# A change to a kernel

A Trainium2 kernel in Tile. Each change is traced through the code before it is run; then its result is given, and at the end why.

## The inputs

From the reference program:

~~~python
D_MODEL = 1024
BATCH = 1
SEQ = 256
DEPTH = 2
CONV_WIDTH = 512
CONV_A_K = 3
N_HEADS = 8
HEAD_DIM = 64
ATTN_WIDTH = N_HEADS * HEAD_DIM
ROT_DIM = HEAD_DIM // 4
ROPE_THETA = 500000.0
MOBA_BLOCK = 256
MOBA_TOPK = 3
Q_CHUNK = 64
LRU_WIDTH = 512
LRU_BLOCKS = 8
LRU_BLOCK_DIM = LRU_WIDTH // LRU_BLOCKS
CONV_C_K = 4
LRU_C = 8.0
N_BRANCHES = 3
IN_COLS = 3 * CONV_WIDTH + 3 * ATTN_WIDTH + 2 * LRU_WIDTH + N_BRANCHES * D_MODEL
D_FF = 2816
N_EXPERTS = 8
TOP_K = 2
EXPERT_FF = 3584
EPS = 1e-6
NEG = -1e30
kernel_name = "hybrid_gated_conv_moba_rglru_moe"
_drawn_inputs = setup_inputs
def setup_inputs(seed: int = 0) -> dict:
    key = jax.random.key(seed)
    ks = iter(jax.random.split(key, 32))
    L = DEPTH
    n_dense = (DEPTH + 1) // 2
    n_moe = DEPTH // 2
    def nrm(shape, fan_in):
        return jax.random.normal(next(ks), shape, jnp.float32) * (fan_in ** -0.5)
    def gain(shape):
        return 1.0 + 0.02 * jax.random.normal(next(ks), shape, jnp.float32)
    def bias(shape):
        return 0.02 * jax.random.normal(next(ks), shape, jnp.float32)
    a0 = jax.random.uniform(next(ks), (L, LRU_WIDTH), jnp.float32, 0.9, 0.999)
    return {
        "x": jax.random.normal(next(ks), (BATCH, SEQ, D_MODEL), jnp.float32),
        "norm_mix": gain((L, D_MODEL)),
        "w_in": nrm((L, D_MODEL, IN_COLS), D_MODEL),
        "conv_a_w": nrm((L, CONV_A_K, CONV_WIDTH), CONV_A_K),
        "wo_a": nrm((L, CONV_WIDTH, D_MODEL), CONV_WIDTH),
        "q_norm": gain((L, HEAD_DIM)),
        "k_norm": gain((L, HEAD_DIM)),
        "wo_b": nrm((L, ATTN_WIDTH, D_MODEL), ATTN_WIDTH),
        "conv_c_w": nrm((L, CONV_C_K, LRU_WIDTH), CONV_C_K),
        "conv_c_b": bias((L, LRU_WIDTH)),
        "rg_w_r": nrm((L, LRU_BLOCKS, LRU_BLOCK_DIM, LRU_BLOCK_DIM), LRU_BLOCK_DIM),
        "rg_b_r": bias((L, LRU_WIDTH)),
        "rg_w_i": nrm((L, LRU_BLOCKS, LRU_BLOCK_DIM, LRU_BLOCK_DIM), LRU_BLOCK_DIM),
        "rg_b_i": bias((L, LRU_WIDTH)),
        "rg_lambda": jnp.log(a0 / (1.0 - a0)),
        "wo_c": nrm((L, LRU_WIDTH, D_MODEL), LRU_WIDTH),
        "w_o": nrm((L, D_MODEL, D_MODEL), D_MODEL),
        "norm_ffn": gain((L, D_MODEL)),
        "ffn_w_gate": nrm((n_dense, D_MODEL, D_FF), D_MODEL),
        "ffn_w_up": nrm((n_dense, D_MODEL, D_FF), D_MODEL),
        "ffn_w_down": nrm((n_dense, D_FF, D_MODEL), D_FF),
        "moe_router": nrm((n_moe, D_MODEL, N_EXPERTS), D_MODEL),
        "moe_w_gate": nrm((n_moe, N_EXPERTS, D_MODEL, EXPERT_FF), D_MODEL),
        "moe_w_up": nrm((n_moe, N_EXPERTS, D_MODEL, EXPERT_FF), D_MODEL),
        "moe_w_down": nrm((n_moe, N_EXPERTS, EXPERT_FF, D_MODEL), EXPERT_FF),
    }
def setup_inputs(seed=0):
    import zlib
    import numpy as np
    out = dict(_drawn_inputs(seed))
    spreads = {}
    factors = {'q_norm': 4.356, 'k_norm': 6.474, 'rg_b_r': 8.0, 'rg_b_i': 6.767}
    for name, (base, spread) in spreads.items():
        noise = np.random.default_rng([zlib.crc32(name.encode()), seed]).standard_normal(out[name].shape)
        drawn = base * np.exp(spread * noise) if base else spread * noise
        out[name] = __import__('jax').numpy.asarray(drawn.astype(out[name].dtype))
    for name, factor in factors.items():
        out[name] = (out[name] * factor).astype(out[name].dtype)
    return out
~~~

## The kernel

This version passes the check below.

~~~python
from collections import deque
import numpy as np
import concourse.bass as bass
import concourse.tile as tile
from concourse import mybir
from concourse._compat import with_exitstack
F32 = mybir.dt.float32
FR = mybir.dt.float32r
I32 = mybir.dt.int32
AF = mybir.ActivationFunctionType
OP = mybir.AluOpType
AX = mybir.AxisListType
PSUM = bass.MemoryType.PSUM
P = 128
D = 1024
KT = 8
S = 256
L = 2
NH = 8
NE = 8
F1 = 2816
FT1 = F1 // P
F2 = 3584
NC2 = F2 // 512
EPS = 1e-6
CAP = 128
RAWS = 6
AHEAD = 2
RATE = 1.25
MRATE = 0.34
TURN = 5
K_ID, K_SUT, K_IOTA, K_MASK = 0, 128, 256, 384
K_COS = 640
K_SIN = 896
K_HSEL = 1152
K_TRI = 1154
K_N = 1218
Q_NM = 0
Q_NF = 16
Q_CA = 32
Q_CC = 56
Q_CB = 88
Q_BR = 96
Q_BI = 104
Q_LAM = 112
Q_QK = 120
Q_RT = 128
Q_N = 192
SWAP = list(range(8, 16)) + list(range(8)) + list(range(16, 32))
XA, BA, CA, QQ, KK, VV, XC, GC, GATE = range(9)
def _b(ap, pos, shape):
    return ap.unsqueeze(pos).to_broadcast(shape)
@with_exitstack
def trunk(ctx, tc, xt, cst, par, rgw, w_in, w_br, w_o, f_gu, f_d, m_g, m_u, m_d, out):
    nc = tc.nc
    dve, act, pe = nc.vector, nc.scalar, nc.tensor
    const = ctx.enter_context(tc.tile_pool(name="const", bufs=1))
    state = ctx.enter_context(tc.tile_pool(name="state", bufs=1))
    raws = ctx.enter_context(tc.tile_pool(name="raws", bufs=6))
    parts = ctx.enter_context(tc.tile_pool(name="parts", bufs=3))
    acts = ctx.enter_context(tc.tile_pool(name="acts", bufs=2))
    xs = [state.tile([P, 4, S], F32, tag=f"x{i}", name=f"x{i}") for i in range(2)]
    def xk(k):
        return xs[k // 4][:, k % 4]
    def x2(k):
        return xs[k // 4][:, k % 4:k % 4 + 2]
    par_t = const.tile([P, Q_N], F32, name="par_t")
    cst_t = const.tile([P, K_N], F32, name="cst_t")
    ones = const.tile([P, P], F32, name="ones")
    nc.gpsimd.memset(ones, 1.0)
    act.dma_start(par_t, par)
    for j in range(4):
        nc.sync.dma_start(x2(2 * j), xt[:, 2 * j:2 * j + 2])
    ident = cst_t[:, K_ID:K_ID + P]
    sut = cst_t[:, K_SUT:K_SUT + P]
    iota = cst_t[:, K_IOTA:K_IOTA + P]
    mask = cst_t[:, K_MASK:K_MASK + 256]
    cosT = cst_t[:, K_COS:K_COS + 256]
    sinT = cst_t[:, K_SIN:K_SIN + 256]
    hsel = cst_t[:, K_HSEL:K_HSEL + 2]
    tri = cst_t[:, K_TRI:K_TRI + 64].rearrange("p (a b) -> p a b", a=8)
    router = par_t[:, Q_RT:Q_RT + 64].rearrange("p (k e) -> p k e", k=KT)
    eps_t = const.tile([P, 1], F32, name="eps_t")
    dve.memset(eps_t, EPS)
    act.activation(const.tile([P, 1], F32, name="warm"), eps_t, AF.Square)
    sp2 = const.tile([P, 8], F32, name="sp2")
    sp4 = const.tile([P, 8], F32, name="sp4")
    hb = const.tile([P, 16], F32, name="hb")
    def softplus_consts():
        lam = par_t[:, Q_LAM:Q_LAM + 8]
        dve.tensor_scalar(hb, par_t[:, Q_BR:Q_BR + 16], 0.5, None, OP.mult)
        t = [const.tile([P, 8], F32, name=f"spt{i}") for i in range(5)]
        a, e, s, q, w = t
        dve.tensor_scalar(a, lam, -1.0, None, OP.mult)
        dve.tensor_tensor(a, a, lam, OP.max)
        act.activation(e, a, AF.Exp, scale=-1.0)
        dve.tensor_scalar(s, e, 2.0, None, OP.add)
        dve.reciprocal(s, s)
        dve.tensor_tensor(s, s, e, OP.mult)
        dve.tensor_tensor(q, s, s, OP.mult)
        dve.memset(w, 1.0 / 15)
        for n in (13, 11, 9, 7, 5, 3, 1):
            dve.tensor_tensor(w, w, q, OP.mult)
            dve.tensor_scalar(w, w, 1.0 / n, None, OP.add)
        dve.tensor_tensor(w, w, s, OP.mult)
        dve.tensor_scalar(a, lam, -1.0, 0.0, OP.mult, OP.max)
        dve.tensor_scalar(w, w, 2.0, None, OP.mult)
        dve.tensor_tensor(w, w, a, OP.add)
        dve.tensor_scalar(sp2, w, -2.0, None, OP.mult)
        dve.tensor_scalar(sp4, w, -4.0, None, OP.mult)
    U, H = 1024, 2048
    def load(raw, src, o, n, pieces=1):
        n = min(n - o, H)
        step = n // pieces
        for i in range(0, n, step):
            nc.sync.dma_start(raw[:, i:i + step], src[:, o + i:o + i + step])
        return raw
    def unit():
        return raws.tile([P, H], F32, tag="raw", name="raw")
    def tiles(src, n, new=unit, pieces=1):
        st = {}
        def get(i):
            o = i * U
            if o % H == 0:
                st["raw"] = load(new(), src, o, n, pieces)
            return split(st["raw"], o % H, min(U, n - o))
        return get
    def split(raw, o, n):
        hi = parts.tile([P, U], FR, tag="whi", name="whi")
        lo = parts.tile([P, U], FR, tag="wlo", name="wlo")
        r = raw[:, o:o + n]
        act.copy(hi[:, :n], r)
        dve.tensor_tensor(lo[:, :n], r, hi[:, :n].bitcast(F32), OP.subtract)
        return hi, lo
    def mm3(ps, wh, wl, at, xh, xl, first, last):
        n = len(xh)
        for k in range(n):
            w = wh[:, (at + k) * P:(at + k + 1) * P]
            pe.matmul(ps, w, xh[k], start=first and k == 0, stop=False)
            pe.matmul(ps, w, xl[k], start=False, stop=False)
        for k in range(n):
            pe.matmul(ps, wl[:, (at + k) * P:(at + k + 1) * P], xh[k], start=False, stop=last and k == n - 1)
    def split_act(hi, lo, src, scale=None):
        if scale is None:
            act.copy(hi, src)
            dve.tensor_tensor(lo, src, hi.bitcast(F32), OP.subtract)
        else:
            act.activation(hi, src, AF.Copy, scale=scale)
            dve.scalar_tensor_tensor(lo, src, scale, hi.bitcast(F32), OP.mult, OP.subtract)
    def two(shape, name):
        t = acts.tile([P, 2] + shape[1:], FR, tag="hx", name=name)
        return t[:, 0], t[:, 1]
    psums = []
    def bank(tag, bufs, name):
        return psums[-1].tile([P, 512], F32, tag=tag, bufs=bufs, name=name)
    def bank2(tag, bufs, name):
        return bank(tag, bufs, name).rearrange("p (a b) -> p a b", a=2)
    class Flow:
        def __init__(self):
            self.ahead = deque()
            self.queue = deque()
            self.lag = []
            self.rate, self.due = 1.0, 0.0
        def push(self, *fs):
            self.queue.extend(fs)
        def soon(self, *fs):
            self.lag.extend(fs)
        def settle(self):
            while self.lag:
                lag, self.lag = self.lag, []
                for f in lag:
                    f()
        def flush(self, n=None):
            while self.queue and (n is None or n > 0):
                self.queue.popleft()()
                n = None if n is None else n - 1
        def until(self, mark):
            while mark not in done:
                self.queue.popleft()()
        def step(self, prep, mm):
            self.ahead.append((prep(), mm))
            if len(self.ahead) > AHEAD:
                self.run()
        def run(self):
            w, mm = self.ahead.popleft()
            lag, self.lag = self.lag, []
            mm(w)
            for f in lag:
                f()
            self.due = min(self.due + self.rate, 3.0)
            self.flush(int(self.due))
            self.due -= int(self.due)
        def end(self):
            while self.ahead:
                self.run()
    flow = Flow()
    done = set()
    def blocks(src, nk, xs, evac, pieces=1, single=False):
        st = {}
        get = tiles(src, nk * 512, pieces=pieces)
        def mm(i):
            def f(w):
                xh, xl = ([x[:, k] for k in range(nk)] if not isinstance(x, list) else x for x in xs())
                hi, lo = w
                n = U // (nk * P)
                for b in range(n):
                    blk_ = i * n + b
                    if blk_ % 2 == 0 or single:
                        st["ps"] = bank2("mm", 3, "ps_mm")
                    mm3(st["ps"][:, blk_ % 2], hi, lo, b * nk, xh, xl, True, True)
                    if single:
                        evac(blk_, st["ps"][:, blk_ % 2])
                    elif blk_ % 2 == 1:
                        evac(blk_ // 2, st["ps"])
            return f
        for i in range(nk * 512 // U):
            flow.step(lambda i=i: get(i), mm(i))
    class Norm:
        def __init__(self, col):
            self.g = par_t[:, col:col + KT]
            self.xh, self.xl = two([P, KT, S], "xg")
            self.ps = bank("sm", 3, "ps_st")
        def pair(self, j):
            self.split(j)
            self.square(j)
            if j == 3:
                flow.soon(self.sums, self.finish)
        def split(self, j):
            for k in (2 * j, 2 * j + 1):
                split_act(self.xh[:, k], self.xl[:, k], xk(k), self.g[:, k:k + 1])
        def square(self, j):
            sq = acts.tile([P, 2, S], F32, tag="sq", bufs=2, name="sq")
            act.activation(sq, x2(2 * j), AF.Square)
            if j == 0:
                self.sq = sq
            else:
                dve.tensor_tensor(self.sq, self.sq, sq, OP.add)
        def sums(self):
            for b in range(2):
                pe.matmul(self.ps[:, :S], ones, self.sq[:, b], start=b == 0, stop=b == 1)
        def finish(self):
            rstd = acts.tile([P, S], F32, tag="rstd", name="rstd")
            act.activation(rstd, self.ps[:, :S], AF.Sqrt, bias=eps_t, scale=1.0 / D)
            dve.reciprocal(rstd, rstd)
            self.rstd, self._rb = rstd, _b(rstd, 1, [P, 2, S])
        @property
        def rb(self):
            return self._rb
        def raw_parts(self):
            return self.xh, self.xl
        def parts(self):
            return self.hh, self.hl
        def normed(self):
            def one(j):
                def f():
                    if j == 0:
                        self.hh, self.hl = two([P, KT, S], "xn")
                    t = acts.tile([P, 2, S], F32, tag="sq", bufs=2, name="xr")
                    dve.tensor_tensor(t, x2(2 * j), self.rb, OP.mult)
                    for b in range(2):
                        k = 2 * j + b
                        split_act(self.hh[:, k], self.hl[:, k], t[:, b], self.g[:, k:k + 1])
                return f
            return [one(j) for j in range(4)]
    class Norms:
        def __init__(self, col):
            self.col = col
        def pair(self, j):
            if j == 0:
                self.norm = Norm(self.col)
            self.norm.pair(j)
    def mixer(l, norm, mp):
        def t2(name, bufs=2, dt=F32):
            return mp.tile([P, 2, S], dt, tag=name, bufs=bufs, name=name)
        rg_t = mp.tile([P, 2, 4, P], F32, tag="rg", name="rg")
        flow.push(lambda: nc.sync.dma_start(rg_t, rgw[l]))
        late, lateA = [], []
        xcp = mp.tile([P, 4, S + 3], F32, tag="xcp", name="xcp")
        nc.gpsimd.memset(xcp[:, :, 0:3], 0.0)
        xcv = [t2("xcv") for _ in range(2)]
        gl = [t2("gl") for _ in range(2)]
        ccw = par_t[:, Q_CC + 16 * l:Q_CC + 16 * l + 16].rearrange("p (k b) -> p k b", k=4)
        ccb = par_t[:, Q_CB + 4 * l:Q_CB + 4 * l + 4]
        def ev_xc(j, ps):
            act.copy(xcp[:, 2 * j:2 * j + 2, 3:S + 3], ps)
            def conv():
                for b in range(2):
                    f = 2 * j + b
                    o = xcv[j][:, b]
                    act.activation(o, xcp[:, f, 3:S + 3], AF.Identity, bias=ccb[:, f:f + 1], scale=ccw[:, 3, f:f + 1])
                    for k in range(3):
                        dve.scalar_tensor_tensor(o, xcp[:, f, k:k + S], ccw[:, k, f:f + 1], o, OP.mult, OP.add)
            late.append(conv)
        def ev_gc(j, ps):
            g = gl[j]
            act.copy(g, ps)
            def gelu():
                w = t2("gt", 3)
                act.activation(w, g, AF.Square, scale=0.044715 ** 0.5)
                dve.scalar_tensor_tensor(w, w, 1.0, g, OP.add, OP.mult)
                act.activation(w, w, AF.Tanh, scale=0.7978845608028654)
                dve.scalar_tensor_tensor(g, w, 1.0, g, OP.add, OP.mult)
            late.append(gelu)
        co = {}
        def recur(j):
            st = {}
            def gates():
                z = [bank2("sm", 3, "ps_z") for _ in range(2)]
                tr, ti = t2("l1", 1), t2("l2", 1)
                for i, t in ((0, tr), (1, ti)):
                    for b in range(2):
                        pe.matmul(z[i][:, b], rg_t[:, i, 2 * j + b], xcv[j][:, b], start=True, stop=True)
                    for b in range(2):
                        c = 8 * i + 4 * l + 2 * j + b
                        act.activation(t[:, b], z[i][:, b], AF.Tanh, bias=hb[:, c:c + 1], scale=0.5)
                st.update(tr=tr, ti=ti)
            def decay():
                tr, ti = st["tr"], st["ti"]
                a, w = t2("l3", 1), t2("l4", 1)
                for b in range(2):
                    f = 4 * l + 2 * j + b
                    act.activation(a[:, b], tr[:, b], AF.Exp, bias=sp4[:, f:f + 1], scale=sp4[:, f:f + 1])
                    act.activation(tr[:, b], tr[:, b], AF.Tanh, bias=sp2[:, f:f + 1], scale=sp2[:, f:f + 1])
                dve.scalar_tensor_tensor(w, a, 1.0, tr, OP.add, OP.mult)
                dve.tensor_scalar(w, w, 0.0, None, OP.min)
                dve.tensor_scalar(a, w, 1.0, None, OP.add)
                dve.scalar_tensor_tensor(w, a, 1.0, w, OP.add, OP.mult)
                dve.scalar_tensor_tensor(ti, ti, 1.0, xcv[j], OP.add, OP.mult)
                act.activation(w, w, AF.Sqrt, scale=-1.0)
                st.update(a=a, w=w)
            def scan():
                a, w, ti, tr = st["a"], st["w"], st["ti"], st["tr"]
                dve.tensor_tensor(ti, ti, w, OP.mult)
                for b in range(2):
                    dve.tensor_tensor_scan(tr[:, b], a[:, b], ti[:, b], 0.0, op0=OP.mult, op1=OP.add)
                dve.scalar_tensor_tensor(ti, gl[j], 0.25, tr, OP.mult, OP.mult)
                if j == 0:
                    co["h"] = mp.tile([P, 4, S], FR, tag="brh", bufs=2, name="ch")
                    co["l"] = mp.tile([P, 4, S], FR, tag="brl", bufs=2, name="cl")
                split_act(co["h"][:, 2 * j:2 * j + 2], co["l"][:, 2 * j:2 * j + 2], ti)
                if j == 1:
                    done.add(f"c{l}")
            return [gates, decay, scan]
        cv = {}
        qk = [[None] * 2 for _ in range(2)]
        ps_st = bank("at", 2, "ps_q")
        ps_s = ps_st[:, 0:32].rearrange("p (i t h) -> p i t h", i=2, t=2)
        def ev_qk(i):
            gain = par_t[:, Q_QK + 4 * l + 2 * i:Q_QK + 4 * l + 2 * i + 2]
            def ev(j, ps):
                sh = t2("gt", 3)
                sq = t2("gt", 3)
                r = mp.tile([P, 2, S], F32, tag=f"qk{i}{j}", name=f"qk{i}{j}")
                act.activation(sq, ps, AF.Square)
                dve.stream_shuffle(sh, ps, SWAP)
                dve.scalar_tensor_tensor(r, ps, gain[:, 0:1], _b(cosT, 1, [P, 2, S]), OP.mult, OP.mult)
                def sums():
                    for b in range(2):
                        for tt in range(2):
                            f = 2 * j + b
                            pe.matmul(ps_s[:, i, tt, 2 * f:2 * f + 2], sq[:, b, tt * P:tt * P + P], hsel, start=True, stop=True)
                flow.soon(sums)
                dve.scalar_tensor_tensor(sh, sh, gain[:, 1:2], _b(sinT, 1, [P, 2, S]), OP.mult, OP.mult)
                dve.tensor_tensor(r, r, sh, OP.add)
                qk[i][j] = r
            return ev
        rqk = mp.tile([P, 2, 2, 8], F32, tag="rqk", name="rqk")
        rq = rqk[:, 0]
        def qk_stats():
            act.activation(rqk, ps_s, AF.Sqrt, bias=eps_t)
            dve.reciprocal(rqk, rqk)
            kx = mp.tile([P, 2, 8, 64], F32, tag="xcp", name="kx")
            for t in range(2):
                act.copy(kx[:, t], _b(rqk[:, 1, t], 2, [P, 8, 64]))
            cv["kx"] = kx
        def k_scale(j):
            def f():
                pk = bank2("sm", 3, "ps_k")
                for b in range(2):
                    f_ = 2 * j + b
                    for t in range(2):
                        w = cv["kx"][:, t, 2 * f_:2 * f_ + 2].rearrange("p h d -> p (h d)")
                        pe.matmul(pk[:, b, t * P:t * P + P], w, ident, start=True, stop=True)
                dve.tensor_tensor(qk[1][j], qk[1][j], pk, OP.mult)
            return f
        v = mp.tile([P, 2, 512], F32, tag="v", name="v")
        def values():
            st = {}
            get = tiles(w_in[l, VV], 4096)
            def mm(i):
                def f(w):
                    hi, lo = w
                    if i == 0:
                        st["ps"] = [bank("mm", 3, "ps_v") for _ in range(2)]
                    hh, hl = norm.raw_parts()
                    for t in range(2):
                        ts = slice(t * P, t * P + P)
                        for xs, w in ((hh, hi), (hl, hi), (hh, lo)):
                            for k in (2 * i, 2 * i + 1):
                                o = (k % 2) * 512
                                pe.matmul(st["ps"][t], xs[:, k, ts], w[:, o:o + 512], start=k == 0 and w is hi and xs is hh,
                                          stop=k == KT - 1 and w is lo)
                    if i == 3:
                        ps, rt = bank("sm", 3, "ps_t"), mp.tile([P, 2], F32, tag="rt", name="rt")
                        for t in range(2):
                            pe.matmul(ps[:, t:t + 1], norm.rstd[:, t * P:t * P + P], ident[:, 0:1], start=True, stop=True)
                        dve.tensor_copy(rt, ps[:, 0:2])
                        for t in range(2):
                            act.activation(v[:, t], st["ps"][t], AF.Copy, scale=rt[:, t:t + 1])
                return f
            for i in range(4):
                flow.step(lambda i=i: get(i), mm(i))
        def ev_xa(j, ps):
            if j == 0:
                cv["xa"] = [t2("xa") for _ in range(2)]
                cv["ua"] = mp.tile([P, 4, S + 2], F32, tag="ua", name="ua")
                nc.gpsimd.memset(cv["ua"][:, :, 0:2], 0.0)
                cv["ah"] = mp.tile([P, 4, S], FR, tag="brh", bufs=2, name="ah")
                cv["al"] = mp.tile([P, 4, S], FR, tag="brl", bufs=2, name="al")
            dve.tensor_tensor(cv["xa"][j], ps, norm.rb, OP.mult)
        caw = par_t[:, Q_CA + 12 * l:Q_CA + 12 * l + 12].rearrange("p (k b) -> p k b", k=3)
        def ev_ca(j, ps):
            ua, xa = cv["ua"], cv["xa"]
            dve.tensor_tensor(ua[:, 2 * j:2 * j + 2, 2:S + 2], xa[j], ps, OP.mult)
            def conv():
                for b in range(2):
                    f = 2 * j + b
                    o = xa[j][:, b]
                    act.activation(o, ua[:, f, 2:S + 2], AF.Copy, scale=caw[:, 2, f:f + 1])
                    for k in range(2):
                        dve.scalar_tensor_tensor(o, ua[:, f, k:k + S], caw[:, k, f:f + 1], o, OP.mult, OP.add)
            def out():
                dve.tensor_tensor(xa[j], xa[j], cv["ba", j], OP.mult)
                split_act(cv["ah"][:, 2 * j:2 * j + 2], cv["al"][:, 2 * j:2 * j + 2], xa[j])
                if j == 1:
                    done.add(f"a{l}")
            lateA.extend([conv, out])
        def ev_ba(j, ps):
            cv["ba", j] = t2(f"l{j + 1}", 1)
            dve.tensor_tensor(cv["ba", j], ps, norm.rb, OP.mult)
        bo = {}
        def pair(f):
            hv = [slice(64 * i, 64 * i + 64) for i in range(2)]
            spans = ((0, slice(0, 128)), (1, slice(128, 384)))
            st = {}
            def scores():
                pss = [bank("at", 2, "ps_s") for _ in range(2)]
                q, k = qk[0][f // 2][:, f % 2], qk[1][f // 2][:, f % 2]
                for i, ps in enumerate(pss):
                    pe.matmul(ps[:, 0:128], q[hv[i], 0:128], k[hv[i], 0:128], start=True, stop=True)
                for i, ps in enumerate(pss):
                    pe.matmul(ps[:, 128:384], q[hv[i], 128:256], k[hv[i]], start=True, stop=True)
                st["sm"] = []
                for i, ps in enumerate(pss):
                    h = 2 * f + i
                    sm = mp.tile([P, 384], F32, tag="sm", bufs=4, name="sm")
                    mx = mp.tile([P, 6], F32, tag="mx", bufs=4, name="mx")
                    for t, sl in spans:
                        dve.tensor_tensor_reduce(sm[:, sl], ps[:, sl], mask[:, 128:256] if t == 0 else mask, rq[:, t, h:h + 1], -3e38,
                                                 OP.add, OP.max, mx[:, t:t + 1])
                    dve.tensor_scalar(mx[:, 0:2], mx[:, 0:2], -0.125, None, OP.mult)
                    for t, sl in spans:
                        act.activation(sm[:, sl], sm[:, sl], AF.Exp, bias=mx[:, t:t + 1], scale=0.125,
                                       accum_out=mx[:, 2 + t:3 + t])
                    dve.reciprocal(mx[:, 4:6], mx[:, 2:4])
                    for t, sl in spans:
                        act.activation(sm[:, sl], sm[:, sl], AF.Copy, scale=mx[:, 4 + t:5 + t])
                    st["sm"].append(sm)
            def turn():
                st["pT"] = []
                for sm in st["sm"]:
                    pt = bank("sm", 3, "ps_pt")
                    for i in range(3):
                        pe.transpose(pt[:, i * P:i * P + P], sm[:, i * P:i * P + P], ident)
                    pT = mp.tile([P, 384], F32, tag="pT", bufs=2, name="pT")
                    act.copy(pT, pt[:, 0:384])
                    st["pT"].append(pT)
            def values():
                po = bank("sm", 3, "ps_o")
                hs = [slice((2 * f + i) * 64, (2 * f + i) * 64 + 64) for i in range(2)]
                for i, pT in enumerate(st["pT"]):
                    pe.matmul(po[hv[i], 0:256], v[:, 0, hs[i]], pT[:, 0:256], start=True, stop=False)
                for i, pT in enumerate(st["pT"]):
                    pe.matmul(po[hv[i], 128:256], v[:, 1, hs[i]], pT[:, 256:384], start=False, stop=True)
                if f == 0:
                    bo["h"] = mp.tile([P, 4, S], FR, tag="brh", bufs=2, name="bh")
                    bo["l"] = mp.tile([P, 4, S], FR, tag="brl", bufs=2, name="bl")
                split_act(bo["h"][:, f], bo["l"][:, f], po[:, 0:256])
                if f == 3:
                    done.add(f"b{l}")
            return scores, turn, values
        mg = mp.tile([P, KT, S], F32, tag="mg", name="mg")
        mo = {}
        def branch(i, n, ys, mark=None):
            sig = {}
            for hf in range(2):
                def ev_g(j, ps):
                    t = t2("gt", 3)
                    act.activation(t, ps, AF.Tanh, scale=0.5)
                    sig[j] = t
                def ev_y(j, ps, hf=hf):
                    q = 4 * hf + 2 * j
                    m = mg[:, q:q + 2]
                    if n == 0:
                        dve.scalar_tensor_tensor(m, sig[j], 1.0, ps, OP.add, OP.mult)
                    else:
                        dve.scalar_tensor_tensor(sig[j], sig[j], 1.0, ps, OP.add, OP.mult)
                        dve.tensor_tensor(m, m, sig[j], OP.add)
                    if n == 2:
                        if q == 0:
                            mo["h"], mo["l"] = two([P, KT, S], "mo")
                        split_act(mo["h"][:, q:q + 2], mo["l"][:, q:q + 2], m, 0.5)
                blocks(w_in[l, GATE + 2 * i + hf], KT, norm.parts, ev_g)
                if mark is not None:
                    flow.until(mark)
                blocks(w_br[l, i, hf], 4, ys, ev_y)
        flow.push(*norm.normed())
        blocks(w_in[l, XA], KT, norm.raw_parts, ev_xa, pieces=2 if l == 0 else 1)
        values()
        flow.push(*norm.normed())
        blocks(w_in[l, BA], KT, norm.raw_parts, ev_ba)
        blocks(w_in[l, QQ], KT, norm.parts, ev_qk(0))
        if l == 0:
            flow.push(softplus_consts)
        blocks(w_in[l, KK], KT, norm.parts, ev_qk(1))
        blocks(w_in[l, CA], KT, norm.parts, ev_ca)
        flow.push(qk_stats, k_scale(0), k_scale(1))
        hs = [pair(f) for f in range(4)]
        flow.push(hs[0][0], hs[1][0])
        flow.rate = RATE
        blocks(w_in[l, XC], KT, norm.parts, ev_xc)
        flow.push(*lateA)
        blocks(w_in[l, GC], KT, norm.parts, ev_gc)
        lq = deque([lambda i=i: late[i]() for i in range(4)] + recur(0) + recur(1))
        for f in range(4):
            flow.push(hs[f][1], lq.popleft(), hs[f][2])
            if f < 2:
                flow.push(hs[f + 2][0])
            flow.push(lq.popleft())
        flow.push(*lq)
        branch(0, 0, lambda: (cv["ah"], cv["al"]), f"a{l}")
        branch(1, 1, lambda: (bo["h"], bo["l"]), f"b{l}")
        flow.rate = 1.0
        branch(2, 2, lambda: (co["h"], co["l"]), f"c{l}")
        flow.end()
        return lambda: (mo["h"], mo["l"])
    def mix_out(l, ms, after, end=True):
        for hf in range(2):
            def ev_o(j, ps, hf=hf):
                q = 4 * hf + 2 * j
                dve.tensor_tensor(x2(q), x2(q), ps, OP.add)
                after(q // 2)
            def ev_1(b, ps, hf=hf):
                k = 4 * hf + b
                dve.tensor_tensor(xk(k), xk(k), ps, OP.add)
                if b % 2 == 1:
                    after(k // 2)
            blocks(w_o[l, hf], KT, ms, ev_o if end else ev_1, single=not end)
        if end:
            flow.end()
    def ffn(norm, after, fp):
        th = fp.tile([P, FT1, S], FR, name="th")
        tl = fp.tile([P, FT1, S], FR, name="tl")
        flow.push(*norm.normed())
        hold = {}
        def ev(c, late):
            def f(j, ps):
                if j == 0:
                    s = fp.tile([P, 2, S], F32, tag="s", bufs=2, name="s")
                    if not late:
                        dve.tensor_tensor(s, ps, norm.rb, OP.mult)
                        act.activation(s, s, AF.Silu)
                    else:
                        act.activation(s, ps, AF.Silu)
                    hold["s"] = s
                else:
                    s = hold["s"]
                    if not late:
                        dve.tensor_tensor(s, s, norm.rb, OP.mult)
                    dve.tensor_tensor(s, s, ps, OP.mult)
                    split_act(th[:, 2 * c:2 * c + 2], tl[:, 2 * c:2 * c + 2], s)
            return f
        for c in range(F1 // 256):
            late = c > 1
            blocks(f_gu[c], KT, norm.parts if late else norm.raw_parts, ev(c, late))
        for m in range(KT):
            st = {}
            get = tiles(f_d[m], FT1 * P)
            def mm(i, m=m, st=st):
                def f(w):
                    hi, lo = w
                    if i == 0:
                        st["ps"] = bank("mm", 3, "ps_d")
                    o, n = 8 * i, min(8, FT1 - 8 * i)
                    mm3(st["ps"][:, :S], hi, lo, 0, [th[:, o + k] for k in range(n)], [tl[:, o + k] for k in range(n)],
                        i == 0, i == 2)
                    if i == 2:
                        dve.tensor_tensor(xk(m), xk(m), st["ps"][:, :S], OP.add)
                        if m % 2 == 1:
                            after(m // 2)
                return f
            for i in range(3):
                flow.step(lambda i=i, get=get: get(i), mm(i))
        flow.end()
    class Moe:
        def __init__(self, ep):
            self.ep = ep
            self.n_raw = 0
            self.x = self.more = None
            self.g = par_t[:, Q_NF + 8:Q_NF + 16]
        def tile(self, shape, name, dt=F32, bufs=1, tag=None):
            return self.ep.tile(shape, dt, tag=tag or name, bufs=bufs, name=name)
        def pair(self, j):
            if j == 0:
                self.acc = self.tile([P, 2, D], "acc")
                self.h2h, self.h2l = two([P, 2, D], "h2")
                self.ps_l = [bank("sm", 3, "ps_l") for _ in range(2)]
                self.ps_v = [bank(t, b, "ps_v") for t, b in (("sm", 3), ("at", 2))]
                self.exact = acts.tile([P, 2, P], FR, tag="rstd", name="exact")
                act.copy(self.exact[:, 0], sut)
                act.copy(self.exact[:, 1], ones)
                self.gr = self.tile([P, KT, 8], "gr")
                dve.tensor_tensor(self.gr, router, _b(self.g, 2, [P, KT, 8]), OP.mult)
            sq = acts.tile([P, 2, S], F32, tag="sq", bufs=2, name="sq")
            if j == 2:
                self.warm = self.tile([P, 1], "warm")
                act.activation(self.warm, eps_t, AF.Sqrt)
            act.activation(sq, x2(2 * j), AF.Square)
            def sums():
                for t in range(2):
                    for k in (2 * j, 2 * j + 1):
                        pe.matmul(self.ps_l[t][:, 0:8], xk(k)[:, t * P:t * P + P], self.gr[:, k], start=k == 0, stop=k == KT - 1)
                if j == 3:
                    self.logits()
            def squares():
                for t in range(2):
                    for k in (2 * j, 2 * j + 1):
                        pe.matmul(self.ps_v[t][:, 0:1], sq[:, k % 2, t * P:t * P + P], ones[:, 0:1], start=k == 0, stop=k == KT - 1)
            def turn():
                ps = bank2(*(("mm", 3) if j < 3 else ("sm", 3)), "ps_tr")
                for t in range(2):
                    for b in range(2):
                        pe.transpose(ps[:, t, b * P:b * P + P], xk(2 * j + b)[:, t * P:t * P + P], ident)
                c = slice(256 * j, 256 * j + 256)
                act.copy(self.h2h[:, :, c], ps)
                act.copy(self.acc[:, :, c], ps)
                def low():
                    dve.tensor_tensor(self.h2l[:, :, c], self.acc[:, :, c], self.h2h[:, :, c].bitcast(F32), OP.subtract)
                if j < 3:
                    low()
                else:
                    self.low = low
            flow.soon(sums, squares, turn)
        def logits(self):
            self.lg = self.tile([P, 2, 8], "lg")
            for t in range(2):
                dve.tensor_copy(self.lg[:, t], self.ps_l[t][:, 0:8])
        def route(self):
            T = self.tile
            lg, self.rt = self.lg, T([P, 2], "rt")
            for t in range(2):
                act.activation(self.rt[:, t:t + 1], self.ps_v[t][:, 0:1], AF.Sqrt, bias=eps_t, scale=1.0 / D)
            act.activation(self.warm, self.rt[:, 0:1], AF.Silu)
            sq, sel = acts.tile([P, 2, S], F32, tag="sq", bufs=2, name="gt"), T([P, 2, 8], "sel", FR)
            gt, eq = (sq[:, i, 0:128].rearrange("p (t a b) -> p t a b", t=2, a=8) for i in range(2))
            la, lb = _b(lg, 2, [P, 2, 8, 8]), _b(lg, 3, [P, 2, 8, 8])
            dve.tensor_tensor(gt, la, lb, OP.is_gt)
            dve.tensor_tensor(eq, la, lb, OP.is_equal)
            dve.tensor_tensor(eq, eq, _b(tri, 1, [P, 2, 8, 8]), OP.mult)
            dve.tensor_tensor(gt, gt, eq, OP.add)
            cnt = T([P, 2, 8], "cnt")
            dve.tensor_reduce(cnt, gt, AX.X, OP.add)
            dve.tensor_scalar(sel, cnt, 1.5, None, OP.is_lt)
            ps_r = bank("sm", 3, "ps_r")
            pe.matmul(ps_r[:, 0:16], self.exact[:, 0], sel.rearrange("p t e -> p (t e)"), start=True, stop=False)
            pe.matmul(ps_r[:, 8:16], self.exact[:, 1], sel[:, 0], start=False, stop=True)
            self.rk = T([P, 2, 8], "rk")
            dve.scalar_tensor_tensor(self.rk, ps_r[:, 0:16].rearrange("p (t e) -> p t e", t=2), 1.0, sel.bitcast(F32), OP.add, OP.mult)
            self.oh0 = self.places(0, self.rk)
            self.low()
            self.sel = sel.bitcast(F32)
        def weigh(self):
            T = self.tile
            lg, sel, rt = self.lg, self.sel, self.rt
            dve.reciprocal(rt, rt)
            ps_n, cmax = bank("sm", 2, "ps_n"), T([P, 1], "cmax")
            pe.matmul(ps_n[:, 0:8], ones, sel[:, 0], start=True, stop=False)
            pe.matmul(ps_n[:, 0:8], ones, sel[:, 1], start=False, stop=True)
            dve.tensor_reduce(cmax, ps_n[:, 0:8], AX.X, OP.max)
            self.cint = T([P, 1], "cint", I32)
            dve.tensor_copy(self.cint, cmax)
            cf, m1 = T([P, 2, 8], "cf"), T([P, 2], "m1")
            dve.tensor_tensor(lg, lg, _b(rt, 2, [P, 2, 8]), OP.mult)
            dve.tensor_reduce(m1, lg, AX.X, OP.max)
            dve.tensor_tensor(cf, lg, _b(m1, 2, [P, 2, 8]), OP.subtract)
            act.activation(cf, cf, AF.Tanh, scale=0.5)
            den = T([P, 2, 8], "den")
            dve.tensor_scalar(den, cf, -1.0, 1.0, OP.mult, OP.add)
            dve.reciprocal(den, den)
            dve.scalar_tensor_tensor(cf, cf, 1.0, den, OP.add, OP.mult)
            dve.tensor_tensor(cf, cf, sel, OP.mult)
            dve.tensor_reduce(m1, cf, AX.X, OP.add)
            dve.reciprocal(m1, m1)
            self.rc = T([P, 2, 8, 2], "rc")
            dve.tensor_copy(self.rc[:, :, :, 0], _b(rt, 2, [P, 2, 8]))
            dve.tensor_tensor(self.rc[:, :, :, 1], cf, _b(m1, 2, [P, 2, 8]), OP.mult)
        def places(self, p, rk):
            oh = self.tile([P, 2, 2, P], "oh", FR)
            shape = [P, 2, 2, P]
            dve.tensor_tensor(oh, iota.unsqueeze(1).unsqueeze(1).to_broadcast(shape), _b(rk[:, :, 2 * p:2 * p + 2], 3, shape), OP.is_equal)
            return oh
        def gather(self, p, oh, tag, bufs):
            if self.x is None:
                self.x = self.tile([P, 2, 3, KT, P], "x_e", FR)
            x = self.x[:, :, 0:2] if p % 2 == 0 else self.x[:, :, 0:3:2]
            fs, hold = [], {}
            for f in range(KT + 1):
                def one(f=f):
                    if f:
                        evac(f - 1)
                    if f < KT:
                        hold[f] = bank2(tag, bufs, "ps_x")[:, 0]
                        for i, src in enumerate((self.h2h, self.h2l)):
                            for t in range(2):
                                pe.matmul(hold[f], src[:, t, f * P:f * P + P], oh[:, t].rearrange("p e s -> p (e s)"),
                                          start=i + t == 0, stop=i + t == 2)
                fs.append(one)
            def evac(f):
                ps = hold[f].rearrange("p (e s) -> p e s", e=2)
                split_act(x[:, 0, :, f], x[:, 1, :, f], ps, self.g[:, f:f + 1])
            return x, fs
        def slots(self, p, oh):
            ps = bank("sm", 2, "ps_rs")
            for e in range(2):
                for t in range(2):
                    pe.matmul(ps[:, 2 * e:2 * e + 2], oh[:, t, e].bitcast(F32), self.rc[:, t, 2 * p + e], start=t == 0, stop=t == 1)
            rs = self.tile([P, 2, 2], "rs", bufs=2)
            dve.tensor_copy(rs, ps[:, 0:4].rearrange("p (e i) -> p e i", e=2))
            return rs
        def back(self, e, oh):
            ps = bank("sm", 2, "ps_c")
            for t in range(2):
                pe.transpose(ps[:, t * P:t * P + P], oh[:, t, e % 2].bitcast(F32), ident)
            ct = acts.tile([P, S], FR, tag="rstd", name="ct")
            act.copy(ct, ps[:, 0:S])
            return ct
        def unit(self):
            r = self.n_raw % (8 + RAWS)
            self.n_raw += 1
            if 2 <= r < 2 + RAWS:
                return self.ep.tile([P, H], F32, tag="raw", bufs=RAWS, name="raw")
            if r < 6 + RAWS:
                return unit()
            if self.more is None:
                self.more = acts.tile([P, 2, H], F32, tag="hx", name="more")
            return self.more[:, r - 6 - RAWS]
        def experts(self, rk, first):
            st = {}
            rk = rk or (lambda: self.rk)
            def gate_up(e, c, i, later=False):
                src = (m_g, m_u)[i]
                hold = {}
                get = tiles(src[e, c], 4096, self.unit)
                def mm(n):
                    def f(w):
                        hi, lo = w
                        x = st["x", e // 2][:, :, e % 2]
                        if n == 0:
                            hold["ps"] = bank("gu", 4, "ps_gu")
                        ps = hold["ps"]
                        for i_, w in ((0, hi), (1, hi), (0, lo)):
                            for k in (2 * n, 2 * n + 1):
                                o = (k % 2) * 512
                                pe.matmul(ps, x[:, i_, k], w[:, o:o + 512], start=k == 0 and w is hi and i_ == 0,
                                          stop=k == KT - 1 and w is lo)
                        if n == 3:
                            rs = st["rs", e // 2][:, e % 2, 0:1]
                            if i == 0:
                                s = acts.tile([P, 512], F32, tag="sq", bufs=2, name="s")
                                act.activation(s, ps, AF.Silu, scale=rs)
                                st["s", e, c] = s
                            else:
                                s = st["s", e, c]
                                dve.scalar_tensor_tensor(s, ps, rs, s, OP.mult, OP.mult)
                    return f
                fs = [lambda n=n: flow.step(lambda: get(n), mm(n)) for n in range(4)]
                if later:
                    return fs
                for f in fs:
                    f()
            def turn(e, c):
                s = st["s", e, c]
                ps = bank("sm", 2, "ps_tt")
                for i in range(4):
                    pe.transpose(ps[:, i * P:i * P + P], s[:, i * P:i * P + P], ident)
                if (e, c) == seq[-1]:
                    t = raws.tile([P, 2, 512], FR, tag="raw", name="t")
                else:
                    t = state.tile([P, 2, 512], FR, tag="x1", name="t")
                split_act(t[:, 0], t[:, 1], ps)
                st["t", e, c] = t
            def down(e, c):
                get = tiles(m_d[e, c], 4096, self.unit, 2 if (e, c) == seq[-1] else 1)
                def mm(n):
                    def f(w):
                        hi, lo = w
                        if c == 0 and n == 0:
                            st["y", e] = [bank("y", 2, "ps_y") for _ in range(2)]
                        t, q = st["t", e, c], n // 2
                        y = st["y", e][q]
                        a, z = c == 0 and n % 2 == 0, c == NC2 - 1 and n % 2 == 1
                        for i, w in ((0, hi), (1, hi), (0, lo)):
                            for b in range(2):
                                k = 2 * (n % 2) + b
                                pe.matmul(y, t[:, i, k * P:k * P + P], w[:, b * 512:b * 512 + 512],
                                          start=a and w is hi and i + b == 0, stop=z and w is lo and b == 1)
                        if z:
                            end = (e, c) == seq[-1]
                            pool, tag = (raws, "raw") if end and q else (state, "x0")
                            ys = pool.tile([P, 2, 512], FR, tag=tag, name="y")
                            split_act(ys[:, 0], ys[:, 1], y, st["rs", e // 2][:, e % 2, 1:2])
                            fs = [combine(e, ys, q, t) for t in range(2)]
                            if end and q == 0:
                                fs = [lambda fs=fs: flow.soon(*fs)]
                            flow.soon(*fs)
                    return f
                for n in range(4):
                    flow.step(lambda n=n: get(n), mm(n))
            def combine(e, ys, q, t):
                def f():
                    ps = bank(*(("gu", 4) if e == NE - 1 else ("sm", 2)), "ps_cb")
                    for i in range(2):
                        pe.matmul(ps, st["ct", e][:, t * P:t * P + P], ys[:, i], start=i == 0, stop=i == 1)
                    c = slice(q * 512, q * 512 + 512)
                    a = self.acc[:, t, c]
                    dve.tensor_tensor(a, a, ps, OP.add)
                    if e == NE - 1:
                        nc.sync.dma_start(out[t * P:t * P + P, c], a)
                return f
            def begin(p, oh=None, tag="sm", bufs=2):
                def f():
                    o = self.places(p, rk()) if oh is None else oh
                    st["x", p], fs = self.gather(p, o, tag, bufs)
                    flow.queue.extendleft(reversed(fs + [lambda: st.update({("rs", p): self.slots(p, o), ("oh", p): o})]))
                return f
            flow.rate = 1.0
            seq = [(e, c) for e in range(NE) for c in range(NC2)]
            def start():
                if first:
                    begin(0, self.oh0, "gu", 4)()
                    flow.flush(KT + 1)
                    flow.queue.extendleft((lambda: None, self.weigh))
                else:
                    begin(0)()
                    flow.flush()
            def rest():
                for n, (e, c) in enumerate(seq):
                    todo = (gate_up(e, c, 0, True) if n else head[AHEAD:]) + gate_up(e, c, 1, True)
                    for i, f in enumerate(todo):
                        f()
                        if n and i == TURN:
                            turn(*seq[n - 1])
                    if n:
                        down(*seq[n - 1])
                    else:
                        flow.rate = MRATE
                    if c == 2:
                        flow.push(lambda e=e: st.update({("ct", e): self.back(e, st["oh", e // 2])}))
                    if c == 3 and e % 2 == 1 and e + 1 < NE:
                        flow.push(begin(e // 2 + 1))
                turn(*seq[-1])
                down(*seq[-1])
                flow.end()
                flow.settle()
                flow.flush()
            head = gate_up(0, 0, 0, True)
            for i in range(AHEAD):
                head[i]()
            return start, rest
    PE, DVE, ACT = mybir.EngineType.PE, mybir.EngineType.DVE, mybir.EngineType.Activation
    with tc.tile_pool(name="psA", bufs=1, space=PSUM) as ps:
        psums.append(ps)
        norm = Norm(Q_NM)
        for j in range(4):
            norm.split(j)
        flow.soon(*[lambda j=j: norm.square(j) for j in range(4)], norm.sums, norm.finish)
        flow.push(lambda: nc.sync.dma_start(cst_t, cst))
        with tc.tile_pool(name="mix0", bufs=1) as pool:
            ms = mixer(0, norm, pool)
        nxt = Norms(Q_NF)
        mix_out(0, ms, nxt.pair)
        norm = nxt.norm
        nxt = Norms(Q_NM + 8)
        with tc.manual_schedule(engines={PE}), tc.tile_pool(name="ffn", bufs=1) as pool:
            ffn(norm, nxt.pair, pool)
        with tc.tile_pool(name="mix1", bufs=1) as pool:
            ms = mixer(1, nxt.norm, pool)
        ep = ctx.enter_context(tc.tile_pool(name="moe", bufs=1))
        m = Moe(ep)
        mix_out(1, ms, m.pair, False)
        start, rest = m.experts(None, True)
        flow.settle()
        flow.flush()
        m.route()
    with tc.tile_pool(name="psB", bufs=1, space=PSUM) as ps:
        psums.append(ps)
        start()
        with tc.manual_schedule(engines={PE, DVE, ACT}):
            rest()
        rk2 = m.tile([P, 2, 8], "rk2")
        dve.tensor_scalar(rk2, m.rk, float(-CAP), None, OP.add)
        most = nc.values_load(m.cint[0:1, 0:1], min_val=0, max_val=S)
        with tc.If(most > CAP):
            start, rest = m.experts(lambda: rk2, False)
            start()
            rest()
def _consts():
    c = np.zeros((P, K_N), np.float32)
    p = np.arange(P)
    c[:, K_ID:K_ID + P] = np.eye(P)
    d = p % 64
    c[:, K_SUT:K_SUT + P] = p[:, None] < p[None, :]
    c[:, K_IOTA:K_IOTA + P] = p[None, :] + 1
    c[:, K_MASK + P:K_MASK + 2 * P] = np.where(p[None, :] <= p[:, None], 0.0, -1e30)
    inv = np.float32(500000.0) ** (-np.arange(0, 16, 2, dtype=np.float32) / np.float32(16))
    ang = np.arange(S, dtype=np.float32)[None, :] * inv.astype(np.float32)[:, None]
    cos, sin = np.cos(ang), np.sin(ang)
    c[:, K_COS:K_COS + S] = 1.0
    for m in range(P):
        if d[m] < 16:
            c[m, K_COS:K_COS + S] = cos[d[m] % 8]
            c[m, K_SIN:K_SIN + S] = sin[d[m] % 8] * (-1.0 if d[m] < 8 else 1.0)
    c[:, K_HSEL] = (p < 64) / 64.0
    c[:, K_HSEL + 1] = (p >= 64) / 64.0
    e = np.arange(8)
    c[:, K_TRI:K_TRI + 64] = (e[None, :] < e[:, None]).reshape(1, 64)
    return c
def _feat(a, n):
    a = np.asarray(a)
    a = a.reshape(a.shape[:-1] + (n, P))
    return np.moveaxis(a, -1, 0).reshape(P, -1)
def _layout(i):
    i = {k: np.asarray(v) for k, v in i.items()}
    d = np.arange(64)
    partner = np.where(d < 8, d + 8, np.where(d < 16, d - 8, d))
    qk = []
    for l in range(L):
        for g in (i["q_norm"][l], i["k_norm"][l]):
            qk += [np.tile(g, 2), np.tile(g[partner], 2)]
    par = np.concatenate([
        _feat(i["norm_mix"], 8), _feat(i["norm_ffn"], 8), _feat(i["conv_a_w"], 4), _feat(i["conv_c_w"], 4),
        _feat(i["conv_c_b"], 4), _feat(i["rg_b_r"], 4), _feat(i["rg_b_i"], 4), _feat(i["rg_lambda"], 4),
        np.stack(qk, 1), i["moe_router"][0].reshape(KT, P, NE).transpose(1, 0, 2).reshape(P, 64)], 1)
    rg = np.zeros((L, P, 2, 4, P), np.float32)
    for n, w in enumerate((i["rg_w_r"], i["rg_w_i"])):
        for b in range(8):
            o = 64 * (b % 2)
            rg[:, o:o + 64, n, b // 2, o:o + 64] = w[:, b]
    def cols(w, width):
        k, n = w.shape[-2:]
        w = w.reshape(w.shape[:-2] + (k // P, P, n // width, width))
        m = w.ndim
        return w.transpose(tuple(range(m - 4)) + (m - 2, m - 3, m - 4, m - 1))
    def fixed(w):
        c = cols(w, P)
        s = c.shape
        c = c.reshape(s[:-4] + (s[-4] // 4, 4) + s[-3:])
        c = np.moveaxis(c, -4, -3)
        return c.reshape(c.shape[:-3] + (-1,))
    w_in = fixed(i["w_in"]).copy()
    w_in[:, VV] = cols(i["w_in"], 512)[:, VV].reshape(L, P, 4096)
    w_br = np.stack([fixed(i[n]) for n in ("wo_a", "wo_b", "wo_c")], 1)
    w_o = fixed(i["w_o"])
    g, u = (cols(i[n][0], P).reshape(F1 // 256, 2, P, 1024) for n in ("ffn_w_gate", "ffn_w_up"))
    f_gu = np.concatenate([g, u], 1).transpose(0, 2, 1, 3).reshape(F1 // 256, P, 4096)
    f_d = cols(i["ffn_w_down"][0], P).reshape(KT, P, FT1 * P)
    m_g, m_u = (cols(i[n][0], 512).reshape(NE, NC2, P, 4096) for n in ("moe_w_gate", "moe_w_up"))
    m_d = i["moe_w_down"][0].reshape(NE, NC2, 4, P, 2, 512).transpose(0, 1, 3, 4, 2, 5).reshape(NE, NC2, P, 4096)
    xt = i["x"][0].T.reshape(KT, P, S).transpose(1, 0, 2)
    a = dict(xt=xt, cst=_consts(), par=par, rgw=rg, w_in=w_in, w_br=w_br, w_o=w_o, f_gu=f_gu, f_d=f_d, m_g=m_g, m_u=m_u, m_d=m_d)
    return {k: np.ascontiguousarray(v) for k, v in a.items()}
def kernel(**inputs):
    import concourse.bacc as bacc
    from concourse.bass_utils import run_bass_kernel_spmd
    arrays = {f"in_{k}": v for k, v in _layout(inputs).items()}
    nc = bacc.Bacc("TRN2", target_bir_lowering=False, num_devices=1)
    args = [nc.dram_tensor(k, a.shape, mybir.dt.from_np(a.dtype), kind="ExternalInput").ap() for k, a in arrays.items()]
    args.append(nc.dram_tensor("out_0_dram", (S, D), F32, kind="ExternalOutput").ap())
    with tile.TileContext(nc) as tc:
        trunk(tc, *args)
    r = run_bass_kernel_spmd(nc, [arrays], core_ids=[0])
    return r.results[0]["out_0_dram"].reshape(1, S, D)
~~~

## The check

Each version is built for the chip and then run in the instruction-level simulator with its race detector on. The run must end, and the outputs must be finite and agree with the reference within bounds. A version can fail by a data race, a semaphore race, a deadlock, NaN or inf, wrong values, a read of memory that it has not written, or a refusal by the build. The simulator fills memory that was never written with NaN and refuses most reads of bytes that still belong to an earlier tile. Tile gives a tile its slot at its first write; tiles of one tag take their slots in the order in which the code first writes them, while other ready work may be reordered; a deadlock over slots is found when the kernel is built. The race detector takes semaphore waits and drains, with what follows from them, as order. Queue order serves between TensorE's matmuls and transposes, except in the row-tile case below; on another engine it does not order a compute instruction's write after an earlier compute instruction's read, whatever the distance. It also counts as data races, when nothing orders them, two engines on one PSUM bank and 32-partition quadrant, reads included; two matmuls from different row tiles of one tiling mode into one bank and quadrant; and two Pool instructions in which different Q7 cores both read or both write the same 16 partitions, the cores being counted from each operand's start partition. A wait on an engine's compute instruction covers its earlier compute instructions. Most reads of SBUF or PSUM bytes last written under another tensor's name are refused, padding included.

## Change 1, to the kernel above

~~~diff
--- before.py
+++ after.py
@@ -295,7 +295,7 @@
             g = gl[j]
             act.copy(g, ps)
             def gelu():
-                w = t2("gt", 3)
+                w = t2("gw", 1)
                 act.activation(w, g, AF.Square, scale=0.044715 ** 0.5)
                 dve.scalar_tensor_tensor(w, w, 1.0, g, OP.add, OP.mult)
                 act.activation(w, w, AF.Tanh, scale=0.7978845608028654)
@@ -453,7 +453,7 @@
                 st["sm"] = []
                 for i, ps in enumerate(pss):
                     h = 2 * f + i
-                    sm = mp.tile([P, 384], F32, tag="sm", bufs=4, name="sm")
+                    sm = mp.tile([P, 384], F32, tag="sm", bufs=2, name="sm")
                     mx = mp.tile([P, 6], F32, tag="mx", bufs=4, name="mx")
                     for t, sl in spans:
                         dve.tensor_tensor_reduce(sm[:, sl], ps[:, sl], mask[:, 128:256] if t == 0 else mask, rq[:, t, h:h + 1], -3e38,
@@ -885,7 +885,7 @@
             norm.split(j)
         flow.soon(*[lambda j=j: norm.square(j) for j in range(4)], norm.sums, norm.finish)
         flow.push(lambda: nc.sync.dma_start(cst_t, cst))
-        with tc.tile_pool(name="mix0", bufs=1) as pool:
+        with tc.manual_schedule(engines={PE}), tc.tile_pool(name="mix0", bufs=1) as pool:
             ms = mixer(0, norm, pool)
         nxt = Norms(Q_NF)
         mix_out(0, ms, nxt.pair)
@@ -893,7 +893,7 @@
         nxt = Norms(Q_NM + 8)
         with tc.manual_schedule(engines={PE}), tc.tile_pool(name="ffn", bufs=1) as pool:
             ffn(norm, nxt.pair, pool)
-        with tc.tile_pool(name="mix1", bufs=1) as pool:
+        with tc.manual_schedule(engines={PE}), tc.tile_pool(name="mix1", bufs=1) as pool:
             ms = mixer(1, nxt.norm, pool)
         ep = ctx.enter_context(tc.tile_pool(name="moe", bufs=1))
         m = Moe(ep)
~~~

### Trace

1. The diff, hunk by hunk.
   - `gelu`: scratch `w` moves from tag `gt` (3 slots) to the new tag `gw` (1 slot), [P,2,256] F32.
   - `scores`: SBUF tag `sm` in the mixer pool goes from 4 slots to 2, [P,384] F32. `mx` stays at 4.
   - The `mix0` pool is opened under `tc.manual_schedule(engines={PE})`, so TensorE keeps code order through `mixer(0, ...)`.
   - `mix1` gets the same. No index, PSUM tag or explicit semaphore changes.

2. `gw`. Does a gelu read bytes it did not write? `act.activation(w, g, AF.Square, ...)` writes all of `w` first. The last read is `dve.scalar_tensor_tensor(g, w, 1.0, g, OP.add, OP.mult)`. The second gelu's Square waits for that read, and nothing in the first gelu waits for the second. Operands remain F32 SBUF. Space: `gw` adds 2048 B and `sm` drops 2 × 1536 = 3072 B, so the pool shrinks by 1024 B. Closed.

3. `sm` with 2 slots. `flow.push(hs[0][0], hs[1][0])` puts scores(0) and scores(1) ahead of turn(0). Scores(0) fills both slots. Scores(1)'s first `tensor_tensor_reduce` into `sm` needs the slot that turn(0)'s `pe.transpose(..., sm[...], ident)` frees. Can TensorE reach turn(0)? Scores(1)'s matmuls need only the `at` banks, which scores(0)'s DVE reads free. Between them and turn(0) come weight matmuls on `mm` banks, whose evacuations do not use `sm`. Scores(2) needs the `at` banks that scores(1)'s reduces free, and these need turn(0), which is earlier in TensorE order. Scores(3) needs turn(1) likewise, also earlier. DVE and ACT are not held to code order, so they can take other work meanwhile. The smaller ring alone makes no cycle.

4. The ordering hunk. Which TensorE instruction waits for something produced by a later one? The one-slot tags of `mp` must be checked. Tag `xcp` has two tiles:
   - `xcp = mp.tile([P, 4, S + 3], F32, tag="xcp", name="xcp")`, first written at mixer start by `nc.gpsimd.memset(xcp[:, :, 0:3], 0.0)`.
   - `kx = mp.tile([P, 2, 8, 64], F32, tag="xcp", name="kx")`, first written in `qk_stats` by `act.copy(kx[:, t], ...)`.
   
   The pool has `bufs=1`. So `kx` gets the slot only after every access to `xcp`: the copies `act.copy(xcp[:, 2 * j:2 * j + 2, 3:S + 3], ps)` and the reads in `conv`.

5. Where do these fall in TensorE order? Each projection is 4096 columns, hence four flow steps, and `AHEAD` is 2. Up to the end of the CA calls, 24 steps have been made and 22 matmul groups run. The queue so far held one `rg` load, eight norm pieces and `softplus_consts`, so it is empty, with `due` at 0. Then `flow.push(qk_stats, k_scale(0), k_scale(1))` follows, then the two scores, and `flow.rate = RATE` is 1.25.
   - XC step 0: runs CA group 2; `due` 1.25, so `qk_stats` is traced; 0.25 left.
   - XC step 1: runs CA group 3; `due` 1.5, so `k_scale(0)` is traced; 0.5 left.
   - XC step 2: runs XC group 0; `due` 1.75, so `k_scale(1)` is traced.
   - XC step 3: runs XC group 1. Groups 2 and 3 run only during the GC steps.
   
   Thus `k_scale(0)`'s matmuls precede every XC matmul in code order.

6. Follow the waits. `pe.matmul(pk[:, b, t * P:t * P + P], w, ident, ...)` reads `w` from `cv["kx"]`, so it waits for the ACT copies into `kx`. Those wait for the slot of `xcp`. That slot waits for `ev_xc`'s copies, which read `ps` from the XC matmuls, and for `conv` after them. With TensorE in code order, the XC matmuls stand behind `k_scale(0)`. The cycle is: k_scale matmul → `kx` copy → release of `xcp` → `ev_xc` copy → XC matmul → k_scale matmul.

7. Can anything break the cycle? Free ACT or DVE order does not help, since the XC bank is not yet computed. `kx` cannot take the slot first: the `xcp` memset stands at the head of the mixer, and tiles of one tag are first written in code order. Before the change TensorE could be scheduled with the XC matmuls ahead of `k_scale`, as nothing in them needs `kx`; that is what let the shared tag work. The new context removes that freedom.

8. Remaining places. The `mix1` hunk has the same code and would make the same cycle. In branch, `sig` holds two `gt` tiles until `ev_y`, within three slots. No NaN or value fault is met, because the schedule never gets that far.

9. Weighing: the `sm` ring and `gw` close. The TensorE order against the shared one-slot tag `xcp` is a certain cycle on every schedule, already in layer 0, and the build should find it as a deadlock over slots.

Verdict before the run: it deadlocks (chance of passing: 4 in 100).

### Result

The version deadlocked.

~~~text
DeadlockException: Deadlock detected!
Tile kx_941 (needed by I-942, InstTensorCopy from kernel.py::374) is waiting for a slot of tag 'xcp' of pool 'mix0' (bufs=1); all of that tag's slots are held by xcp_115.
Tile whi_1016 (needed by I-1018, InstTensorCopy from kernel.py::132) is waiting for a slot of tag 'whi' (without tag= or offset=, a tile's tag is its name) of pool 'parts' (bufs=3); all of that tag's slots are held by whi_910, whi_944, whi_981.
Tile raw_1497 (needed by I-1498, InstDMACopy from kernel.py::116) is waiting for a slot of tag 'raw' (without tag= or offset=, a tile's tag is its name) of pool 'raws' (bufs=6); all of that tag's slots are held by raw_1097, raw_1166, raw_1235, raw_1315, raw_1419, raw_979.
If the tiles on a line above must be live at the same time, raise bufs= for their tag or give some of them another tag.
  line 989, in kernel: with tile.TileContext(nc) as tc:
~~~

## Trying a fix

Step 6's cycle is the fault: kx_941 waits for xcp_115's only slot of pool mix0. The whi_1016 and raw_1497 lines are likely the stalled weight stream. kx needs a slot free before XC; mg's, unwritten until branch, serves both layers and adds no bytes.

~~~diff
--- before.py
+++ after.py
@@ -370,5 +370,5 @@
             act.activation(rqk, ps_s, AF.Sqrt, bias=eps_t)
             dve.reciprocal(rqk, rqk)
-            kx = mp.tile([P, 2, 8, 64], F32, tag="xcp", name="kx")
+            kx = mp.tile([P, 2, 8, 64], F32, tag="mg", name="kx")
             for t in range(2):
                 act.copy(kx[:, t], _b(rqk[:, 1, t], 2, [P, 8, 64]))
~~~

kx takes the empty mg slot, and its last readers, the k_scale matmuls, precede the branch matmuls whose evacuations first write mg. kx needs 4096 B of 8192 B, so space is unchanged, and mg writes each slice before reading it. The remaining risk is a hidden cycle: ch waits for ah until branch 0 ends, but gates(1) needs only free PSUM banks, so TensorE should still reach those matmuls. Chance of passing: 87 in 100.

The patched version passed the check.

The run confirms that moving `kx` to `mg` cures the cycle that the message reports in `mix0`, and `mix1` builds too, as `mixer` serves both layers; the patched version was not run on a chip. All four hunks stay and passed together, none proven alone. `mg`'s first write now waits for `k_scale(1)`, already ahead on TensorE. "xcp_115's only slot of pool mix0" is tag `xcp`'s only slot. "gates(1) needs only free PSUM banks" omits `rg_t` and `xcv[1]`.

## Why change 1 failed

The deciding rule is that tiles of one tag are first written in code order, so in a one-slot tag the second tile waits for every use of the first. It comes from the check's text; the cycle comes from the code. Before the change TensorE was free to run the XC matmuls ahead of `k_scale`, and that protected the same lines. The build stops while instructions are being ordered, so no program exists.

The trace in hindsight. Steps 4 to 6 decided it. One count in step 5 is false: "one `rg` load, eight norm pieces and `softplus_consts`" is 10 entries, but `flow.push(lambda: nc.sync.dma_start(cst_t, cst))` was queued before the mixer, so 11. The 22 runs still empty the queue, and the later trips recount as written. Step 7's claim that free TensorE order had protected the tag fits the first kernel's pass. Step 8's claim of the same cycle in `mix1` was not shown by a run, as the message names `mix0`. The patched version keeps `gw` and the 2-slot `sm`, so its pass bears out steps 2 and 3 for these together with the manual order.

To carry over. When an engine is newly held to code order, list the tags with more tiles than slots, and check that a slot comes free for each later tile without needing an instruction of that engine placed behind one that waits for that tile.
